# A change to a kernel

A Trainium2 kernel in Tile. Each change is traced through the code before it is run; then its result is given, and at the end why.

## The inputs

From the reference program:

~~~python
D_MODEL = 1024
BATCH = 1
SEQ = 512
DEPTH = 2
DEC_BATCH = 8
DEC_SEQ = 1
PAST_LEN = 4096
PAGE_SIZE = 128
N_EVEN = (DEPTH + 1) // 2
N_ODD = DEPTH // 2
CONV_W = 4
CHUNK = 64
EPS = 1e-6
GDN_HEADS = 8
GDN_DK = 128
GDN_DV = 128
GDN_KW = GDN_HEADS * GDN_DK
GDN_VW = GDN_HEADS * GDN_DV
GDN_CONV_DIM = 2 * GDN_KW + GDN_VW
GLA_HEADS = 4
GLA_DK = D_MODEL // 2 // GLA_HEADS
GLA_DV = D_MODEL // GLA_HEADS
GLA_KW = GLA_HEADS * GLA_DK
GLA_VW = GLA_HEADS * GLA_DV
GLA_RANK = 16
GLA_TAU = 16.0
SSD_DI = 2 * D_MODEL
SSD_P = 64
SSD_HEADS = SSD_DI // SSD_P
SSD_N = 128
SSD_G = 4
SSD_CONV_DIM = SSD_DI + 2 * SSD_G * SSD_N
EVEN_SPLITS = (GDN_KW, GDN_KW, GDN_VW, GDN_VW, GDN_HEADS, GDN_HEADS, GLA_KW, GLA_KW, GLA_VW, GLA_VW, GLA_RANK)
EVEN_IN = sum(EVEN_SPLITS)
EVEN_OUT = GDN_VW + GLA_VW
ODD_SPLITS = (SSD_DI, SSD_CONV_DIM, SSD_HEADS)
ODD_IN = sum(ODD_SPLITS)
kernel_name = 'hybrid_gdn_gla_ssd_decode_step'
_first_inputs = setup_inputs
~~~

The reference program's inputs, by name, type and shape:

~~~text
x_prompt: float32 [1, 512, 1024]
x_sample: float32 [8, 1, 1024]
state_gdn_conv: float32 [1, 8, 3, 3072]
state_gdn: float32 [1, 8, 8, 128, 128]
state_gla: float32 [1, 8, 4, 128, 256]
state_ssd_conv: float32 [1, 8, 3, 3072]
state_ssd: float32 [1, 8, 32, 64, 128]
e_pre_g: float32 [1, 1024]
e_post_g: float32 [1, 1024]
e_w_in: float32 [1, 1024, 7200]
e_conv_w: float32 [1, 4, 3072]
e_conv_b: float32 [1, 3072]
gdn_a_log: float32 [1, 8]
gdn_dt_bias: float32 [1, 8]
gdn_norm_g: float32 [1, 128]
gla_w_lr: float32 [1, 16, 512]
gla_b_lr: float32 [1, 512]
gla_norm_g: float32 [1, 256]
e_w_out: float32 [1, 2048, 1024]
o_pre_g: float32 [1, 1024]
o_post_g: float32 [1, 1024]
o_w_in: float32 [1, 1024, 5152]
ssd_conv_w: float32 [1, 4, 3072]
ssd_conv_b: float32 [1, 3072]
ssd_dt_bias: float32 [1, 32]
ssd_a_log: float32 [1, 32]
ssd_d: float32 [1, 32]
ssd_norm_g: float32 [1, 2048]
o_w_out: float32 [1, 2048, 1024]
~~~

## The kernel

This version passes the check below. Parts that the changes do not touch are left out, as marked.

~~~python
from contextlib import ExitStack
import concourse.bass as bass
import concourse.tile as tile
from concourse import mybir
from concourse._compat import with_exitstack
from concourse.masks import make_identity
F32 = mybir.dt.float32
F32R = mybir.dt.float32r
BF16 = mybir.dt.bfloat16
U8 = mybir.dt.uint8
AF = mybir.ActivationFunctionType
ALU = mybir.AluOpType
MULT, ADD, SUB, MIN, MAX, POW = ALU.mult, ALU.add, ALU.subtract, ALU.min, ALU.max, ALU.pow
P = 128
D = 1024
NK = D // P
TP = 512
NS = 8
T = TP + NS
HALF = (slice(0, 256), slice(256, T))
GROUPS = ((0, 1), (2, 3, 4))
C = 128
NC = TP // C
EPS = 1e-6
GH = 8
LH = 4
SH = 32
SG = 4
E_K, E_V, E_GG, E_B, E_A = 1024, 2048, 3072, 4096, 4104
E_LQ, E_LK, E_LV, E_LG, E_LR = 4112, 4624, 5136, 6160, 7184
O_X, O_B, O_C, O_DT = 2048, 4096, 4608, 5120
DKS = float(128 ** -0.5)
POOL_SPLIT = ((0, 8), (5, 8), (3, 8), (0, 8))
NXR = 2
PSET = ()
HEADN = 2
HEADT = ("dec", 2)
BG = 10
WARM = 17
AT = (2, 4, 6, 6, 7)
WEN = "dp"
STAGE = ("st", 4)
FINE = 0
SLOW = (3, 4)
SQD = ((0, 0), (1, 0), (2, 0), (3, 0))
SHARE = ((0, 0),(1,0), (2, 0), (3, 0), (4, 0)), ((0, 0), (2, 0))
LAST = (5, {7: ("dec", 2), 6: ("st",), 5: ("mix",)}), (4, {7: ("dec", 2), 6: ("st",)})
ALIAS = {}
# ... lines 49 to 58 left out
    state_ssd: bass.AP,
    e_pre_g: bass.AP,
    e_post_g: bass.AP,
    e_w_in: bass.AP,
    e_conv_w: bass.AP,
    e_conv_b: bass.AP,
    gdn_a_log: bass.AP,
    gdn_dt_bias: bass.AP,
    gdn_norm_g: bass.AP,
    gla_w_lr: bass.AP,
    gla_b_lr: bass.AP,
    gla_norm_g: bass.AP,
    e_w_out: bass.AP,
    o_pre_g: bass.AP,
    o_post_g: bass.AP,
    o_w_in: bass.AP,
    ssd_conv_w: bass.AP,
    ssd_conv_b: bass.AP,
    ssd_dt_bias: bass.AP,
    ssd_a_log: bass.AP,
    ssd_d: bass.AP,
    ssd_norm_g: bass.AP,
    o_w_out: bass.AP,
    y_prompt: bass.AP,
    y_sample: bass.AP,
    gdn_conv_p: bass.AP,
    gdn_p: bass.AP,
    gla_p: bass.AP,
    ssd_conv_p: bass.AP,
    ssd_p: bass.AP,
    gdn_conv_s: bass.AP,
    gdn_s: bass.AP,
    gla_s: bass.AP,
    ssd_conv_s: bass.AP,
    ssd_s: bass.AP,
):
    nc = tc.nc
    act, dve, pool, pe = nc.scalar, nc.vector, nc.gpsimd, nc.tensor
    dma = nc.sync.dma_start
    cst = ctx.enter_context(tc.tile_pool(name="cst", bufs=1))
    wrk = ctx.enter_context(tc.tile_pool(name="wrk", bufs=1))
    drm = ctx.enter_context(tc.tile_pool(name="drm", bufs=1, space=bass.MemoryType.DRAM))
    psm = ctx.enter_context(tc.tile_pool(name="psm", bufs=1, space=bass.MemoryType.PSUM))
    BUFS = {
        "raw": 2, "w": 5, "ua": 16, "ub": 16, "kq": 8, "ap": 8, "vg": 8, "f1": 4, "pre": 3, "inv": 4, "ch": 5, "of": 4, "dec": 5, "hp": 1, "tail": 1, "kqg": 2, "sg": 2,
        "st": 2, "sb": 2, "smc": 6, "smp": 4, "sms": 9, "jk": 1, "c5": 4, "c2": 1, "jd": 1, "nss": 1, "nrs": 1, "ors": 3, "smt": 1, "s1": 3, "u1": 2, "s2": 3, "smh": 6, "sp": 2, "row": 2,
    }
    npo = [0]
    phase = [0]
    PBUFS = {"pj": 2, "po": 1, "pf": 1, "pr": 2, "px": 1, "ps": 1}
    uid = [0]
    def sb(shape, dt=F32, tag="f1"):
        uid[0] += 1
        return wrk.tile(shape, dt, name=f"{tag}_{uid[0]}", tag=tag, bufs=BUFS[tag])
    def const(shape, name, dt=F32):
        return cst.tile(shape, dt, name=name)
    def bank(tag):
        uid[0] += 1
        if tag == "po":
            tag = ("po", "pf")[npo[0] % 2 if phase[0] < 2 else 0]
            npo[0] += 1
        return psm.tile([P, 512], F32, name=f"{tag}_{uid[0]}", tag=tag, bufs=PBUFS[tag])
    def scratch(shape, name):
        return drm.tile(shape, F32, name=name)
    def c4(ap):
        return ap.rearrange("p (c t) -> p c t", c=NC)
    def bc3(ap, n):
        return ap.unsqueeze(2).to_broadcast([ap.shape[0], ap.shape[1], n])
    def tt(eng, out, a, b, op):
        eng.tensor_tensor(out, a, b, op=op)
    def stt(out, a, s, b, op0, op1):
        dve.scalar_tensor_tensor(out, a, s, b, op0=op0, op1=op1)
    def chunk(c):
        return slice(c * C, (c + 1) * C)
    def chunk_sums(out, src):
        for c in range(NC):
            dve.tensor_tensor_scan(out[:, chunk(c)], ones[0:src.shape[0], :], src[:, chunk(c)], 0.0, op0=MULT, op1=ADD)
    def load_rows(main, extra, tags, between=None):
        rows = []
        for i in range(NC + 1):
            if i == 2 and between:
                between()
            src = main[i * P:(i + 1) * P, :] if i < NC else extra
            rows.append([])
            for q in range(2):
                xt = sb([P, TP], tag=tags[2 * i + q])[0:src.shape[0], :]
                dma(xt, src[:, q * TP:(q + 1) * TP])
                rows[i].append(xt)
        return rows
    def load_w(w, row0, col0):
        raw = sb([P, NK, P], tag="raw")
        dma(raw, w[row0:row0 + D, col0:col0 + P].rearrange("(k p) c -> p k c", p=P))
        return raw
    def xblock(rows, i, k):
        return rows[i][k // 4][:, (k % 4) * P:(k % 4 + 1) * P]
    ident = const([P, P], "ident")
    make_identity(nc, ident)
    ones = const([P, P], "ones")
    pool.memset(ones, 1.0)
    warm = bank("px")
    for i in range(WARM):
        pe.matmul(warm[:, 0:P], ones, ones, start=True, stop=True)
    nhalf = const([P, 64], "nhalf")
    pool.memset(nhalf, -0.5)
    phalf = const([P, 8], "phalf")
    pool.memset(phalf, 0.5)
    epsc = const([P, 1], "epsc")
    pool.memset(epsc, EPS)
    grow = sb([NK, P], tag="f1")
    first = []
    def early():
        dma(grow, e_pre_g[0].rearrange("(t f) -> t f", f=P))
        first.append(load_w(e_w_in[0], 0, E_K))
# ... lines 172 to 177 left out
    pe.transpose(gps[:, 0:NK], grow, ident[0:NK, 0:NK])
    gpre = const([P, NK], "gpre")
    act.activation(gpre, gps[:, 0:NK], AF.Copy)
    vrow = [sb([P, P], tag="f1") for _ in range(3)]
# ... lines 182 to 193 left out
    def load_wk(w, ks, col0):
        raw = sb([P, NK, P], tag="raw")
        for h in range(2):
            src = w[ks[4 * h] * P:(ks[4 * h] + 4) * P, col0:col0 + P]
            dma(raw[:, 4 * h:4 * h + 4], src.rearrange("(k p) c -> p k c", p=P))
        return raw
# ... lines 200 to 204 left out
    PJ = ["pj", "pj"]
    def split_w(raw, tag="w", parts=1, fine=None):
        out = []
        for r in range(parts):
# ... lines 209 to 211 left out
            wl = sb([P, n, P], F32R, tag="sb" if tag == "mix" else tag)
# ... lines 213 to 217 left out
            act.activation(wh, rv, AF.Copy)
            n_, m_ = POOL_SPLIT[3 if phase[0] == 0 and bg else phase[0]]
            m_ = m_ * n // NK if (nsplit[0] % 10 in PSET if PSET and phase[0] == 2 else n_ and nsplit[0] % n_ == n_ - 1) else 0
            for eng, k in ((dve, slice(0, n - m_)), (pool, slice(n - m_, n))):
                if k.start < k.stop:
# ... lines 223 to 226 left out
    def project_half(wts, rhs, b):
        ps = bank(PJ[npj[0] % len(PJ)])[:, 0:HALF[b].stop - HALF[b].start]
        npj[0] += 1
        for k in range(NK):
            uh, ul = rhs[k]
            wh, wl = wts[k]
            pe.matmul(ps, wh, uh[b], start=(k == 0), stop=False)
            pe.matmul(ps, wh, ul[b], start=False, stop=False)
            i0 = pe.matmul(ps, wl, uh[b], start=False, stop=(k == NK - 1))
        lastmm[:] = [i0.ins]
        return ps
    def project(wts, rhs):
        return [project_half(wts, rhs, b) for b in range(2)]
    def split_tile(tag):
        if tag == "u":
            return sb([P, 256], F32R, tag="ua"), sb([P, T - 256], F32R, tag="ub")
        t = sb([P, T], F32R, tag=tag)
        return t[:, HALF[0]], t[:, HALF[1]]
    def tick():
        for _ in range(BG):
            if bg and next(bg[0], None) is None:
                bg.pop(0)
    def drain():
        while bg:
            if next(bg[0], None) is None:
                bg.pop(0)
    def proj(w, col0, rhs, row0=0):
        tick()
        return project(split_w(load_w(w, row0, col0)), rhs)
    def hsl(ap, b):
        return ap[:, HALF[b]]
    def rsqrt_cols(out, ssum, scale, eps):
        pool.tensor_scalar(out, ssum, scale, eps, op0=MULT, op1=ADD)
        return pool.tensor_tensor(out, out, nhalf[0:out.shape[0], 0:out.shape[1]], op=POW)
    def norm_turn(rows, out, gain, tags, shared=False):
        ss = sb([P, NC + 1, 2], tag="nss")
        rs = sb([P, NC + 1], tag="nrs")
        u = [(split_tile("u"), split_tile(tags[k])) for k in range(NK)]
        def scales(c):
            n = P if c < NC else NS
            for q in range(2):
                if shared and q == 0:
                    junk = sb([P, TP], BF16, tag="dec")
                    dve.scalar_tensor_tensor(junk[0:n, :], rows[c][q], 1.0 / D, rows[c][q], op0=MULT, op1=MULT, accum_out=ss[0:n, c, q:q + 1])
                elif (c, q) in SQD:
                    dve.scalar_tensor_tensor(out[c][q], rows[c][q], 1.0 / D, rows[c][q], op0=MULT, op1=MULT, accum_out=ss[0:n, c, q:q + 1])
                else:
                    junk = sb([P, TP], BF16, tag="jk")
                    act.activation(junk[0:n, :], rows[c][q], AF.Square, scale=1.0 / 32.0, accum_out=ss[0:n, c, q:q + 1])
            if shared and c in SLOW:
                tt(pool, rs[0:n, c:c + 1], ss[0:n, c, 0:1], ss[0:n, c, 1:2], ADD)
                pool.tensor_scalar(rs[0:n, c:c + 1], rs[0:n, c:c + 1], 1.0, EPS, op0=MULT, op1=ADD)
            else:
                stt(rs[0:n, c:c + 1], ss[0:n, c, 0:1], EPS, ss[0:n, c, 1:2], ADD, ADD)
            norms.append(pool.tensor_tensor(rs[0:n, c:c + 1], rs[0:n, c:c + 1], nhalf[0:n, 0:1], op=POW))
        def half(b, between={}):
            for c in GROUPS[b]:
                if not (shared and b):
                    scales(c)
            for q in range(2):
                for c in GROUPS[b]:
                    dve.tensor_scalar(out[c][q], rows[c][q], rs[0:rows[c][q].shape[0], c:c + 1], None, op0=MULT)
            for k in range(NK):
                ps = bank(("po", "pr")[k % 2 if shared else b])
                for i, c in enumerate(GROUPS[b]):
                    n = P if c < NC else NS
                    pe.transpose(ps[:, i * P:i * P + n], xblock(out, c, k), ident[0:n, 0:n])
                pv = ps[:, 0:HALF[b].stop - HALF[b].start]
                uh, ul = u[k]
                i1 = act.activation(uh[b], pv, AF.Copy, scale=gain(k))
                i2 = dve.scalar_tensor_tensor(ul[b], pv, gain(k), uh[b].bitcast(F32), op0=MULT, op1=SUB)
                for f in between.get(k, ()):
# ... lines 299 to 306 left out
    WE = {"pp": (pool, pool), "dp": (dve, pool), "dd": (dve, dve), "pd": (pool, dve)}[WEN]
    half(0, between)
    xrs = [const([P, 3 + T], f"xr{i}") for i in range(NXR)]
    for xr in xrs:
        pool.memset(xr[:, 0:3], 0.0)
    xri = [0]
    sm = sb([P, T], tag="smt")
    for b in range(2):
        for i, dst in ((0, xrs[0][:, 3:3 + T]), (1, sm)):
# ... lines 316 to 321 left out
    for j, n in ((2, nv), (0, 120), (1, 120)):
        pe.transpose(vps[:, j * P:j * P + n], vrow[j][0:n, :], ident[0:n, 0:n])
    vcol = const([P, nv], "vcol")
    act.activation(vcol, vps[:, 2 * P:2 * P + nv], AF.Copy)
    vhalf = const([P, nv], "vhalf")
    act.activation(vhalf, vps[:, 2 * P:2 * P + nv], AF.Copy, scale=0.5)
    cvw = [const([P, 120], f"cvw{j}") for j in range(2)]
    for j in range(2):
        act.activation(cvw[j], vps[:, j * P:j * P + 120], AF.Copy, scale=0.5)
    start.close()
    def vec(nm, i=0, half=False):
        t = vhalf if half else vcol
        return t[:, voff[nm] + i:voff[nm] + i + 1]
    last1 = const([P, P], "last1")
    pool.memset(last1, 0.0)
    pool.affine_select(last1, last1, pattern=[[0, P]], compare_op=ALU.not_equal, fill=1.0,
                       base=-(P - 1), channel_multiplier=1)
    tri1 = const([P, P], "tri1")
    pool.memset(tri1, 1.0)
    pool.affine_select(tri1, tri1, pattern=[[1, P]], compare_op=ALU.is_ge, fill=0.0,
                       base=0, channel_multiplier=-1)
    tri = tri1.unsqueeze(1).to_broadcast([P, NC, P])
    tri8 = const([P, P], "tri8", U8)
    with tc.issue_after(norms[-1].ins):
        pool.tensor_copy(tri8, tri1)
    gsc = const([P, 4], "gsc")
    pool.memset(gsc, 0.0)
    dma(gsc[32:40, 0:1], gdn_dt_bias.rearrange("o h -> h o"))
    dma(gsc[32:40, 1:2], gdn_a_log.rearrange("o h -> h o"))
    dma(gsc[0:32, 2:3], ssd_dt_bias.rearrange("o h -> h o"))
    dma(gsc[0:32, 3:4], ssd_a_log.rearrange("o h -> h o"))
    drow = const([P, SH], "drow")
    dma(drow, ssd_d.to_broadcast([P, SH]))
    dcol = const([P, 16], "dcol")
    for hh in range(2):
        pool.tensor_copy(dcol[hh * 64:(hh + 1) * 64, :], drow[hh * 64:(hh + 1) * 64, hh:SH:2])
    def conv_history(state, cw, name):
        hp = sb([P, 24, NS], tag="hp")
        for g in range(3):
            rows = sb([24, D], tag="st")
            dma(rows, state[0, :, :, g * D:(g + 1) * D].rearrange("b i f -> (b i) f"))
            ps = bank("ps")
# ... lines 364 to 366 left out
            dst = hp[:, g * 8:(g + 1) * 8, :]
            tmp = sb([P, 8, NS], tag="sms")
            for i in range(3):
                w = bc3(cw[:, i * 24 + g * 8:i * 24 + (g + 1) * 8], NS)
# ... lines 371 to 377 left out
    def conv(halves, j, cw, hp, tail, dst):
        xr = xrs[xri[0] % NXR]
        xri[0] += 1
        a = bank("pf") if phase[0] == 2 else sb([P, TP], tag="f1")
        for b in range(2) if halves else ():
            act.activation(hsl(xr[:, 3:3 + T], b), halves[b], AF.Copy)
        act.activation(a, xr[:, 3:3 + TP], AF.Identity, scale=cw[:, 72 + j:73 + j], bias=cw[:, 96 + j:97 + j])
        act.activation(tail[:, :, j], halves[1][:, 253:264] if halves else xr[:, TP:TP + 11], AF.Copy)
        for i in range(3):
            stt(a, xr[:, i:i + TP], cw[:, i * 24 + j:i * 24 + j + 1], a, MULT, ADD)
        th = sb([P, TP], tag="f1")
        act.activation(th, a, AF.Tanh)
        stt(dst[:, 0:TP], th, 1.0, a, ADD, MULT)
    def conv_samples(tail, cw, hp, j0, n, step, dst):
        js = slice(j0, j0 + step * (n - 1) + 1, step)
        a = sb([P, n, NS], tag="sms")
        tt(pool, a, tail[:, 3:11, js].rearrange("p b j -> p j b"), bc3(cw[:, 72:96][:, js], NS), MULT)
        tt(pool, a, a, hp[:, js, :], ADD)
        th = sb([P, n, NS], tag="sms")
        act.activation(th, a, AF.Tanh)
        tt(pool, th, th, a, MULT)
        tt(pool, dst, th, a, ADD)
    def conv_states(tail, hist, out_p, out_s):
        dma(out_s[0, :, 0:2, :], hist[0, :, 1:3, :])
        for c0, n in ((0, 3), (3, 4), (7, 4)):
            ps = bank("ps")
            pe.transpose(ps[0:n * 24, 0:P], tail[:, c0:c0 + n].rearrange("p c t -> p (c t)"), ident)
            rows = sb([n * 24, P], tag="row")
            act.activation(rows, ps[0:n * 24, 0:P], AF.Copy)
            if c0 == 0:
                dma(out_p[0, 0].rearrange("c (t f) -> (c t) f", f=P), rows)
            else:
                for c in range(n):
                    dma(out_s[0, c0 - 3 + c, 2, :].rearrange("(t f) -> t f", f=P), rows[c * 24:(c + 1) * 24, :])
    def gate(halves, g=None):
        g = g or sb([P, T], tag="vg")
        th = sb([P, T], tag="f1")
        for b in range(2) if halves else ():
            act.activation(hsl(g, b), halves[b], AF.Copy)
        act.activation(th, g, AF.Tanh, scale=0.5)
        stt(g, th, 1.0, g, ADD, MULT)
        return g
# ... lines 420 to 432 left out
    def log_sigmoid(z_, tag):
        e_ = sb([P, T], tag=tag)
        w_ = sb([P, T], tag=tag)
        stt(e_, z_, -1.0, z_, MULT, MIN)
        act.activation(e_, e_, AF.Exp)
        dve.tensor_scalar(w_, e_, 1.0, None, op0=ADD)
        stt(e_, w_, -1.0, e_, ADD, SUB)
        act.activation(w_, w_, AF.Ln)
        tt(pool, w_, w_, e_, SUB)
        stt(z_, z_, 0.0, w_, MIN, SUB)
    wlr = sb([P, TP], tag="c2")
# ... lines 444 to 460 left out
    sbc = sb([P, 2, GH, NS], tag="c5")
    dma(sbc, sdr.unsqueeze(0).to_broadcast([P, 2, GH, NS]))
    ps = bank("pr")
# ... lines 464 to 471 left out
    ps = bank("pr")
# ... lines 473 to 493 left out
    osm = sb([P, 16, NS], tag="c5")
# ... lines 495 to 497 left out
    skq = sb([P, GH, NS, 2], tag="c5")
    svg = sb([P, 2, GH, NS], tag="c5")
# ... lines 500 to 503 left out
        rb = sb([P, TP], tag="pre")
# ... lines 505 to 508 left out
        act.activation(dm, dm, AF.Exp, scale=-1.0)
# ... lines 510 to 521 left out
        ssk = sb([P, NC], tag="smp")
        rec = sb([P, NC], tag="smp")
        junk = sb([P, C], BF16, tag="jd")
# ... lines 525 to 543 left out
    def gdn_qk(h):
        kq[h] = sb([P, T], tag="kq"), sb([P, T], tag="kq")
        for m, col in ((0, E_K), (1, 0)):
            conv(proj(e_w_in[0], col + h * P, u0) if h + m else None, (8 if m == 0 else 0) + h, cvw[0], hpe, taile, kq[h][m])
        gdn_matrices(h)
    def gdn_blocks(h0):
        n = 64
        ub = sb([P, 32, 32], tag="st")[0:n]
        dma(ub, udr[h0:h0 + 4].rearrange("h c b j t -> (h c b) j t"))
        mb = sb([P, 32, 32], tag="st")[0:n]
# ... lines 554 to 556 left out
        tmpb = sb([P, 32, 32], tag="sb")[0:n]
# ... lines 558 to 575 left out
        ps = bank("px")[:, 0:256].rearrange("p (c t) -> p c t", c=NC)
# ... lines 577 to 582 left out
        ps = bank("px")[:, 0:256].rearrange("p (c t) -> p c t", c=NC)
# ... lines 584 to 593 left out
        ps = bank("px")[:, 0:256].rearrange("p (c t) -> p c t", c=NC)
# ... lines 595 to 598 left out
        ps = bank("px")[:, 0:256].rearrange("p (c t) -> p c t", c=NC)
# ... lines 600 to 604 left out
    def gdn_chain(heads):
# ... lines 606 to 618 left out
            sos.append(sb([P, NC], tag="smc"))
# ... lines 620 to 630 left out
                us.append(sb([P, C], tag="u1"))
# ... lines 632 to 635 left out
                sn = sb([P, C], tag="s1")
# ... lines 637 to 643 left out
                junk = sb([P, 256], BF16, tag="jk")[:, 0:C]
                act.activation(junk, pos[i][:, cs], AF.Square, accum_out=sos[i][:, c:c + 1])
        for i, (h, vT, g) in enumerate(heads):
            dma(gdn_p[0, 0, h], ss[i])
            r = sb([P, NC], tag="smc")
# ... lines 649 to 659 left out
            else:
                kept[h] = of
    def gdn_samples(h0):
        hs = slice(h0, h0 + 4)
        n = 4 * NS
# ... lines 665 to 667 left out
        sq = sb([P, 3, 4, NS], tag="sms")
# ... lines 669 to 671 left out
        ps = bank("ps")
        pe.matmul(ps[:, 0:3 * n], ones, sq.rearrange("p a h b -> p (a h b)"), start=True, stop=True)
        rk = sb([P, 3, 4, NS], tag="sms")
# ... lines 675 to 679 left out
        kn = sb([P, 4, NS], tag="sms")
        tt(dve, kn, kv, rk[:, 0], MULT)
        er = sb([P, 4, NS], tag="sms")
        tt(dve, er, seg[:, hs], rk[:, 0], MULT)
        oo = sb([P, 4, NS], tag="sms")
# ... lines 685 to 688 left out
            st = sb([P, NS, C], tag="st")
# ... lines 690 to 694 left out
            rows = sb([P, 256], tag="row")
# ... lines 696 to 701 left out
            uu = sb([P, NS], tag="sms")
# ... lines 703 to 705 left out
            t2 = sb([P, NS], tag="sms")
# ... lines 707 to 711 left out
            ur = sb([NS, 256], tag="row")
# ... lines 713 to 715 left out
            ubc = sb([P, NS, C], tag="sb")
# ... lines 717 to 722 left out
        ps = bank("ps")
        pe.matmul(ps[:, 0:n], ones, sq[:, 0].rearrange("p h b -> p (h b)"), start=True, stop=True)
        rr = sb([P, n], tag="sms")
# ... lines 726 to 738 left out
        b_ = sb([P, TP], tag="dec")
# ... lines 740 to 748 left out
        em = sb([P, NC], tag="smc")
        al = sb([P, NC], tag="smc")
        el = sb([P, NC], tag="smc")
# ... lines 752 to 754 left out
        las = sb([P, NS], tag="smc")
        act.activation(las, la[:, TP:T], AF.Exp)
        return e1, e2, em, al, el, las
    def gla_head(h, dec):
# ... lines 759 to 773 left out
        q_ = sb([P, T], tag="kqg")
        k_ = sb([P, T], tag="kqg")
# ... lines 776 to 785 left out
        ps = bank("pr")
# ... lines 787 to 790 left out
        ps = bank("pr")
# ... lines 792 to 796 left out
        so = sb([P, NC], tag="smc")
        s_ = None
        pos = []
        for c in range(NC):
# ... lines 801 to 805 left out
                sp = sb([P, 256], tag="sp")
# ... lines 807 to 811 left out
            sn = sb([P, 256], tag="s2")
            act.activation(sn, pd[:, 0:256], AF.Copy, scale=el[:, c:c + 1])
            if c:
                stt(sn, s_, al[:, c:c + 1], sn, MULT, ADD)
            for s in range(2):
                es = slice(s * P, (s + 1) * P)
                pe.matmul(po[:, es], pm[:, c, :], vtok[s][:, c, :], start=True, stop=(c == 0))
                if c:
                    pe.matmul(po[:, es], q_[:, cs], sp[:, es], start=False, stop=True)
            s_ = sn
            junk = sb([P, 256], BF16, tag="jk")
            act.activation(junk, po, AF.Square, accum_out=so[:, c:c + 1])
        dma(gla_p[0, 0, h], s_)
        r = sb([P, NC], tag="smc")
        rsqrt_cols(r, so, 1.0 / 256.0, EPS)
        on = [sb([P, NC, C], tag="ch") for _ in range(2)]
# ... lines 828 to 831 left out
        for s in range(2):
# ... lines 833 to 835 left out
            for c in range(NC):
                pe.transpose(pt[:, chunk(c)], on[s][:, c, :], ident)
            of = sb([P, T], tag="of")[:, 0:TP]
            stt(of, pt, vec("glag", s, True), g[:, 0:TP], MULT, MULT)
            dma(odr[8 + 2 * h + s], of)
        ps = bank("ps")
        for s in range(2):
            pe.transpose(ps[0:NS, s * P:(s + 1) * P], sg[:, 2 + s], ident)
        vr = sb([NS, 256], tag="row")
        act.activation(vr, ps[0:NS, 0:256], AF.Copy)
        vd = scratch([NS, 256], f"vd{h}")
        dma(vd, vr)
        qs = sb([P, 2, NS], tag="sms")
        tt(pool, qs[:, 0], sg[:, 0], las, MULT)
        tt(pool, qs[:, 1], sg[:, 0], sg[:, 1], MULT)
        ps = bank("ps")
        pe.matmul(ps[:, 0:NS], ones, qs[:, 1], start=True, stop=True)
        qk = sb([P, NS], tag="sms")
        act.activation(qk, ps[:, 0:NS], AF.Copy)
        pq = bank("ps")
        for hb in range(2):
            b0 = hb * 4
            st = sb([P, 4, 256], tag="st")
            dma(st, state_gla[0, b0:b0 + 4, h].rearrange("b d e -> d b e"))
            for b in range(4):
                pe.matmul(pq[b * 32:b * 32 + 32, hb * 256:hb * 256 + 256],
                          qs[:, 0, b0 + b:b0 + b + 1].to_broadcast([P, 32]), st[:, b, :], start=True, stop=True)
            vb = sb([P, 4, 256], tag="sb")
            dma(vb, vd[b0:b0 + 4].unsqueeze(0).to_broadcast([P, 4, 256]))
            for b in range(4):
                act.activation(st[:, b, :], st[:, b, :], AF.Copy, scale=las[:, b0 + b:b0 + b + 1])
                stt(st[:, b, :], vb[:, b, :], sg[:, 1, b0 + b:b0 + b + 1], st[:, b, :], MULT, ADD)
            dma(gla_s[0, b0:b0 + 4, h].rearrange("b d e -> d b e"), st)
        os_ = sb([P, 2, NS], tag="sms")
        rows = sb([P, TP], tag="sb")
        act.activation(rows, pq, AF.Copy)
# ... lines 872 to 874 left out
        act.activation(os_.rearrange("p s (r b) -> p r s b", r=2), pq.rearrange("p (r s b x) -> p r s b x", r=2, s=2, x=32)[:, :, :, :, 0], AF.Copy)
        qv = sb([P, 2, NS], tag="sms")
        tt(pool, qv, sg[:, 2:4], qk.unsqueeze(1).to_broadcast([P, 2, NS]), MULT)
        tt(pool, os_, os_, qv, ADD)
        sq = sb([P, 2, NS], tag="sms")
        tt(pool, sq, os_, os_, MULT)
        ps = bank("ps")
        for s in range(2):
            pe.matmul(ps[:, 0:NS], ones, sq[:, s, :], start=(s == 0), stop=(s == 1))
        rr = sb([P, NS], tag="sms")
        dve.tensor_scalar(rr, ps[:, 0:NS], 1.0 / 256.0, EPS, op0=MULT, op1=ADD)
        tt(pool, rr, rr, nhalf[:, 0:NS], POW)
        tt(pool, os_, os_, rr.unsqueeze(1).to_broadcast([P, 2, NS]), MULT)
        tt(pool, os_, os_, sg[:, 4:6], MULT)
        tt(pool, osm[:, 8 + 2 * h:10 + 2 * h], os_, bc3(vhalf[:, voff["glag"]:voff["glag"] + 2], NS), MULT)
    def gdn_pair(h0):
        heads = []
        for h in (h0, h0 + 1):
            vT = sb([P, T], tag="vg")
            g = conv_gate(e_w_in[0], (E_V + h * P, E_GG + h * P), u0, 16 + h, cvw[0], hpe, taile, vT, h == GH - 1)
            pool.tensor_copy(svg[:, 1, h], g[:, TP:T])
            heads.append((h, vT, g))
        gdn_chain(heads)
    def gdn_front(w):
        for h in range(4 * w, 4 * w + 4):
            if h == 4 * w + 2:
                dec = gla_decay(2 * w)
            gdn_qk(h)
        bg.append(gdn_blocks(4 * w))
        gla_head(2 * w, dec)
        drain()
# ... lines 906 to 920 left out
    lastsp = []
    def load_rhs(dr, smp, ks, tags, stage, m):
        rhs = [(split_tile(tags[j][0]), split_tile(tags[j][1])) for j in range(NK)]
        for b in range(2):
            n = HALF[b].stop - HALF[b].start
            for j in range(0, NK, m):
                k = ks[j]
                if k in kept:
                    for i in range(m) if b else ():
                        pool.tensor_copy(kept[k + i][:, TP:T], smp[:, k + i, :])
                    xs = [hsl(kept[k + i], b) for i in range(m)]
                else:
                    x_ = sb([P, m, 256 + NS], tag=stage)
                    dma(x_[:, :, 0:256], dr[k:k + m, :, b * 256:(b + 1) * 256].rearrange("k p t -> p k t"))
                    if b:
                        pool.tensor_copy(x_[:, :, 256:256 + NS], smp[:, k:k + m, :])
                    xs = [x_[:, i, 0:n] for i in range(m)]
                for i in range(m):
# ... lines 939 to 944 left out
        return rhs
    def out_project(w, dr, smp, ks, gname, rtags, ptags, mid, add, ltags, share, last, done):
        late, lates = last
        part = []
        rhs = load_rhs(dr, smp, ks[0], rtags[0], *STAGE)
        with tc.issue_after(lastsp[0]), tc.issue_after(lastsp[1]):
            mid()
        wts = {}
        for i, b in [(i, b) for b in range(2) for i in range(2)] + [(i, b) for i in range(2, NK) for b in range(2)]:
# ... lines 954 to 956 left out
            act.activation(part[i][b], project_half(wts[i], rhs, b), AF.Copy)
        rhs = load_rhs(dr, smp, ks[1], rtags[1], "dec", 2)
        rows = add()
        acc = sb([P, T], tag="ch")
        rs = sb([P, NC + 1], tag="ors")
        low, obs, wts, sqs, ogs, sums = {}, {}, {}, {}, {}, {}
        def column_sums(ps, at, src, b):
            for c in GROUPS[b]:
                n = P if c < NC else NS
                pe.matmul(ps[0:n, at + c:at + c + 1], src[:, c * P:c * P + n], ones[:, 0:1], start=True, stop=True)
        def parts_of(b):
            return ((P, slice(2 * b, 2 * b + 2)), (NS, slice(NC, NC + 1)))[0:1 + b]
        for i, b in [(i, b) for i in range(NK - late) for b in range(2)] + [(i, b) for b in range(2) for i in range(NK - late, NK)]:
# ... lines 970 to 974 left out
            if i % 4 == 0:
                for c in GROUPS[b]:
                    obs[c] = bank(("po", "po", "pr", "pr", "ps")[c])
            hv = project_half(wts[i], rhs, b)
            o = part[i][b]
            tt(dve, o, o, hv, ADD)
            act.activation(hsl(sqs[i], b), o, AF.Square)
            act.activation(hsl(ogs[i], b), o, AF.Copy, scale=vec(gname, i))
            for c in GROUPS[b]:
                n = P if c < NC else NS
                pe.transpose(obs[c][0:n, (i % 4) * P:(i % 4 + 1) * P], ogs[i][:, c * P:c * P + n], ident)
            if 0 < i < NK - late and b == 1:
                tt(pool, acc, acc, sqs[i], ADD)
            elif NK - late <= i < NK - 1:
# ... lines 989 to 994 left out
            if i == NK - 2:
                ps = bank("px")
                sums[b] = ps, sb([P, NC + 1], tag="ors")
                column_sums(ps, 0, acc, b)
                for n, cs in parts_of(b):
                    dve.tensor_scalar(sums[b][1][0:n, cs], ps[0:n, cs], 1.0 / D, EPS, op0=MULT, op1=ADD)
            if i == NK - 1:
                ps, base = sums[b]
                column_sums(ps, 8, sqs[i], b)
                for n, cs in parts_of(b):
                    stt(rs[0:n, cs], ps[0:n, cs.start + 8:cs.stop + 8], 1.0 / D, base[0:n, cs], MULT, ADD)
                    tt(pool, rs[0:n, cs], rs[0:n, cs], nhalf[0:n, cs], POW)
                for q in range(2):
                    for c in GROUPS[b]:
                        n = P if c < NC else NS
                        if (c, q) in share:
                            act.activation(low[c], low[c], AF.Copy, scale=rs[0:n, c:c + 1])
                            tt(pool, rows[c][0], low[c], rows[c][0], ADD)
                        else:
                            stt(rows[c][q], obs[c][0:n, :] if q else low[c], rs[0:n, c:c + 1], rows[c][q], MULT, ADD)
                done(b, rows, low)
    hdr = scratch([T, D], "hdr")
    def next_layer(b, rows, low):
        for c in GROUPS[b]:
            n = P if c < NC else NS
            nrm[c][0] = low[c]
            for q in range(2):
                dma(hdr[c * P:c * P + n, q * TP:(q + 1) * TP], rows[c][q])
        turn(b, rows)
    RT = ["pre"] * 3 + ["inv"] * 4 + ["of"] * 3
    nrm = [[None, None] for c in range(NC + 1)]
    turns = []
    def turn(b, rows):
        if not turns:
            for c in range(NC + 1):
                n = P if c < NC else NS
                nrm[c][1] = sb([P, TP], tag="ap")[0:n, :]
            turns.append(norm_turn(rows, nrm, lambda k: vec("opre", k), ["u"] * (NK - 1) + ["smt"]))
        turns[0][1](b)
    hpo = []
    def after_gdn():
        gdn_samples(4)
        conv_states(taile, state_gdn_conv, gdn_conv_p, gdn_conv_s)
        hpo.append(conv_history(state_ssd_conv, cvw[1], "hpo"))
    phase[0] = 1
    out_project(e_w_out[0], odr, osm, ((0, 1, 2, 3, 8, 9, 10, 11), (4, 5, 6, 7, 12, 13, 14, 15)), "epost",
                ([("u", "u")] * NK, [("kq", "ap")] * 4 + [("vg", "vg")] * 4), ["kq"] * 4 + ["ap"] * 4,
                after_gdn, lambda: load_rows(x_prompt[0], x_sample[:, 0, :], RT),                ["kq"] * 4 + ["of"], SHARE[0], LAST[0], next_layer)
    u1 = turns[0][0]
    PJ.append("px")
    phase[0] = 2
    hpo = hpo[0]
    nsplit[0] = HEADN
    wsm1 = sb([P, NK, P], tag="raw")
    pool.memset(wsm1, 0.0)
    dma(wsm1[:, :, 0:32], o_w_in[0, :, O_DT:O_DT + 32].rearrange("(k p) c -> p k c", p=P))
    z2 = sb([P, T], tag="ch")
    za = sb([P, T], tag="ch")
    wts = [split_w(wsm1), split_w(load_w(o_w_in[0], 0, O_B)), split_w(load_w(o_w_in[0], 0, O_C), *HEADT)]
    for b in range(2):
        for i in range(3):
            ph = project_half(wts[i], u1, b)
            if i == 0:
                dve.tensor_scalar(hsl(z2, b), ph, gsc[:, 2:3], -1.0, op0=ADD, op1=MULT)
            else:
                act.activation(hsl(xrs[(xri[0] + i - 1) % NXR][:, 3:3 + T], b), ph, AF.Copy)
    log_sigmoid(z2, "pre")
    sd = sb([P, T], tag="ch")
    ea1 = const([P, 1], "ea1")
    with tc.issue_after(i1.ins):
        act.activation(ea1, gsc[:, 3:4], AF.Exp)
    pool.memset(sd, 0.0)
    dve.tensor_scalar(sd[0:32, :], z2[0:32, :], -1.0, None, op0=MULT)
    dve.tensor_scalar(za[0:32, :], z2[0:32, :], ea1[0:32, :], None, op0=MULT)
    chunk_sums(sd[32:64, 0:TP], za[0:32, 0:TP])
    act.activation(sd[32:64, TP:T], za[0:32, TP:T], AF.Exp)
    ldr = scratch([SH, TP], "ldr")
    dma(ldr, sd[32:64, 0:TP])
    s2d = scratch([2, 2, 16, NS], "s2d")
    for m in range(2):
        for hh in range(2):
            dma(s2d[hh, m], sd[m * 32 + hh:m * 32 + 32:2, TP:T])
    lay1 = sb([P, TP], tag="c2")
    sc2 = lay1[:, 256:512].rearrange("p (m j b) -> p m j b", m=2, j=16)
    for hh in range(2):
        dma(sc2[hh * 64:(hh + 1) * 64], s2d[hh].unsqueeze(0).to_broadcast([64, 2, 16, NS]))
    ps = bank("pr")
    for c in range(NC):
        pe.transpose(ps[:, chunk(c)], sd[:, chunk(c)], ident)
    dtl = lay1[:, 0:256].rearrange("p (c h) -> p c h", c=NC)
    act.activation(dtl, c4(ps)[:, :, 0:64], AF.Copy)
    lamc = dtl[:, :, 32:64]
    ps = bank("pr")
    pe.matmul(ps[:, 0:256], last1, dtl.rearrange("p c h -> p (c h)"), start=True, stop=True)
    pv = ps[:, 0:256].rearrange("p (c h) -> p c h", c=NC)[:, :, 32:64]
    slast = sb([P, NC, SH], tag="c5")
    xdc = sb([P, NC, SH], tag="c5")
    act.activation(slast, pv, AF.Exp)
    tt(dve, xdc, pv, lamc, SUB)
    act.activation(xdc, xdc, AF.Exp)
    tailo = sb([P, 11, 24], tag="tail")
    ysm = sb([P, 16, NS], tag="c5")
    zsm = sb([P, 16, NS], tag="c5")
    def sample_norm(g):
        gs = slice(4 * g - 4, 4 * g + 4)
        tt(pool, ysm[:, gs], ysm[:, gs], zsm[:, gs], MULT)
        sq = sb([P, 2, 4, NS], tag="sms")
        yv = ysm[:, gs].rearrange("p (g j) b -> p g j b", g=2)
        tt(pool, sq, yv, yv, MULT)
        sr = sb([P, 2, NS], tag="sms")
        dve.reduce_sum(sr, sq.rearrange("p g j b -> p g b j"), axis=mybir.AxisListType.X)
        ps = bank("ps")
        pe.matmul(ps[:, 0:16], ones, sr.rearrange("p g b -> p (g b)"), start=True, stop=True)
        rr = sb([P, 16], tag="sms")
        dve.tensor_scalar(rr, ps[:, 0:16], 0.25 / 512.0, EPS, op0=MULT, op1=ADD)
        tt(pool, rr, rr, nhalf[:, 0:16], POW)
        tt(pool, yv, yv, rr.rearrange("p (g b) -> p g b", g=2).unsqueeze(2).to_broadcast([P, 2, 4, NS]), MULT)
        v0 = voff["ssdg"] + 4 * g - 4
        tt(pool, ysm[:, gs], ysm[:, gs], bc3(vhalf[:, v0:v0 + 8], NS), MULT)
    left = []
    def ssd_group(g):
        bcm = [sb([P, T], tag="kq") for _ in range(2)]
        for m, col in ((0, O_B), (1, O_C)):
            conv(proj(o_w_in[0], col + g * P, u1) if g else None, 16 + 4 * m + g, cvw[1], hpo, tailo, bcm[m])
        b_, c_ = bcm
        ps = bank("pr")
        for c in range(NC):
            pe.transpose(ps[:, chunk(c)], b_[:, chunk(c)], ident)
        btk = sb([P, NC, C], tag="kqg")
        act.activation(btk, c4(ps), AF.Copy)
        ps = bank("po")
        for c in range(NC):
            pe.matmul(ps[:, chunk(c)], b_[:, chunk(c)], c_[:, chunk(c)], start=True, stop=True)
        cbm = sb([P, NC, C], tag="kqg")
        tt(dve, cbm, c4(ps), tri, MULT)
        bcs = sb([P, 2, NS], tag="sms")
        conv_samples(tailo, cvw[1], hpo, 16 + g, 2, 4, bcs)
        ps = bank("ps")
        for m in range(2):
            pe.transpose(ps[0:NS, m * P:(m + 1) * P], bcs[:, m], ident)
        br = sb([NS, 256], tag="row")
        act.activation(br, ps[0:NS, 0:256], AF.Copy)
        bd = scratch([2, NS, P], f"bd{g}")
        for m in range(2):
            dma(bd[m], br[:, m * P:(m + 1) * P])
        bcb = [[sb([P, 4, P], tag="inv") for _ in range(2)] for _ in range(2)]
        for m in range(2):
            for q in range(2):
                dma(bcb[m][q], bd[m:m + 1, 4 * q:4 * q + 4].to_broadcast([P, 4, P]))
        bc = sb([P, NS], tag="sms")
        tt(pool, bc, bcs[:, 0], bcs[:, 1], MULT)
        ps = bank("ps")
        pe.matmul(ps[:, 0:NS], ones, bc, start=True, stop=True)
        bcv = sb([P, NS], tag="smh")
        act.activation(bcv, ps[:, 0:NS], AF.Copy)
        xds = sb([P, 4, NS], tag="smh")
        ysr = sb([P, 4, NS], tag="smh")
        def sample_x(p):
            gs = slice(4 * g + 2 * p, 4 * g + 2 * p + 2)
            xs = sb([P, 2, NS], tag="sms")
            conv_samples(tailo, cvw[1], hpo, gs.start, 2, 1, xs)
            xd_ = xds[:, 2 * p:2 * p + 2]
            tt(pool, xd_, xs, sc2[:, 0, gs], MULT)
            tt(pool, xs, xs, bc3(dcol[:, gs], NS), MULT)
            xb = sb([P, 2, NS], tag="sms")
            tt(pool, xb, xd_, bcv.unsqueeze(1).to_broadcast([P, 2, NS]), MULT)
            tt(pool, ysm[:, gs], xs, xb, ADD)
        def sample_state(j):
            pr = 4 * g + j
            st = sb([P, NS, P], tag="st")
            dma(st, state_ssd[0, :, 2 * pr:2 * pr + 2].rearrange("b h p n -> (h p) b n"))
            tmp = sb([P, NS, P], tag="sb")
            for q in range(2):
                tt(pool, tmp[:, 4 * q:4 * q + 4], bcb[1][q], st[:, 4 * q:4 * q + 4], MULT)
            dve.reduce_sum(ysr[:, j], tmp, axis=mybir.AxisListType.X)
            tmp = sb([P, NS, P], tag="sb")
            for q in range(2):
                tt(pool, tmp[:, 4 * q:4 * q + 4], bcb[0][q], bc3(xds[:, j, 4 * q:4 * q + 4], P), MULT)
            for b in range(NS):
                act.activation(st[:, b], st[:, b], AF.Copy, scale=sc2[:, 1, pr, b:b + 1])
            tt(dve, st, st, tmp, ADD)
            dma(ssd_s[0, :, 2 * pr:2 * pr + 2].rearrange("b h p n -> (h p) b n"), st)
            if j == 3:
                gs = slice(4 * g, 4 * g + 4)
                ya = sb([P, 4, NS], tag="sms")
                tt(pool, ya, ysr, sc2[:, 1, gs], MULT)
                tt(pool, ysm[:, gs], ysm[:, gs], ya, ADD)
                if g % 2 == 1:
                    sample_norm(g)
        def samples(j):
            if g < SG - 1:
                sample_state(j)
            else:
                left.append(lambda: sample_state(j))
        yt, xd, gts = [], [], []
        for j in range(4):
            pr = 4 * g + j
            h0 = 2 * pr
            x_ = sb([P, T], tag="kq")
            gt = conv_gate(o_w_in[0], (O_X + pr * P, pr * P), u1, pr, cvw[1], hpo, tailo, x_, pr == 15)
            pool.tensor_copy(zsm[:, pr], gt[:, TP:T])
            gts.append(gt)
            if j % 2 == 1:
                sample_x(j // 2)
            if j > 1:
                samples(j - 2)
            ps = bank("pr")
            for c in range(NC):
                pe.transpose(ps[:, chunk(c)], x_[:, chunk(c)], ident)
            sh = [P, NC, 2, 64]
            xdt = sb([P, NC, 2, 64], tag="ch")
            px = ps.rearrange("p (c h e) -> p c h e", c=NC, h=2)
            na = 4 if j == 3 else 0
            for c in range(na):
                for hh in range(2):
                    act.activation(xdt[:, c, hh], px[:, c, hh], AF.Copy, scale=dtl[:, c, h0 + hh:h0 + hh + 1])
            if na < NC:
                tt(dve, xdt[:, na:], px[:, na:], dtl[:, na:, h0:h0 + 2].unsqueeze(3).to_broadcast([P, NC - na, 2, 64]), MULT)
            xd.append(sb([P, NC, P], tag="ap"))
            tt(pool, xd[j].rearrange("p c (h e) -> p c h e", h=2), xdt,
               xdc[:, :, h0:h0 + 2].unsqueeze(3).to_broadcast(sh), MULT)
            po = bank("po")
            rbs = []
            for hh in range(2):
                h = h0 + hh
                rb = sb([P, TP], tag="dec")
                rbs.append(rb)
                dma(rb, ldr[h:h + 1, :].to_broadcast([P, TP]))
                for c in range(NC):
                    act.activation(rb[:, chunk(c)], rb[:, chunk(c)], AF.Relu, scale=-1.0, bias=lamc[:, c, h:h + 1])
                act.activation(rb, rb, AF.Exp, scale=-1.0)
                tt(dve, c4(rb), c4(rb), cbm, MULT)
            for c in range(NC):
                for hh in range(2):
                    pe.matmul(po[hh * 64:hh * 64 + 64, chunk(c)], xdt[:, c, hh, :], rbs[hh][:, chunk(c)], start=True, stop=True)
            yt.append(sb([P, T], tag="of"))
            y = yt[j][:, 0:TP]
            stt(y, x_[:, 0:TP], dcol[:, pr:pr + 1], po, MULT, ADD)
        for j in (2, 3):
            samples(j)
        hs = []
        s_ = None
        h0 = 8 * g
        for c in range(NC):
            ps = bank("pr")
            for j in range(4):
                pe.matmul(ps[:, j * P:(j + 1) * P], btk[:, c, :], xd[j][:, c, :], start=True, stop=True)
            sn = sb([P, 512], tag="ap")
            if c:
                sh = [P, 8, 64]
                tt(pool, sn.rearrange("p (h e) -> p h e", h=8), s_.rearrange("p (h e) -> p h e", h=8),
                   slast[:, c, h0:h0 + 8].unsqueeze(2).to_broadcast(sh), MULT)
                tt(dve, sn, sn, ps, ADD)
            else:
                act.activation(sn, ps, AF.Copy)
            s_ = sn
            hs.append(sn)
        ps = bank("pr")
        for j in range(4):
            pe.transpose(ps[:, j * P:(j + 1) * P], s_[:, j * P:(j + 1) * P], ident)
        so = sb([P, 4, P], tag="ch")
        act.activation(so, ps.rearrange("p (j n) -> p j n", j=4), AF.Copy)
        dma(ssd_p[0, 0, h0:h0 + 8].rearrange("(j h) p n -> (h p) j n", h=2), so)
        acc = sb([P, TP], tag="ch")
        for j in range(4):
            pr = 4 * g + j
            y = yt[j][:, 0:TP]
            gt = gts[j]
            el = sb([P, TP], tag="pre")
            for hh in range(2):
                dma(el[hh * 64:hh * 64 + 64, :], ldr[2 * pr + hh:2 * pr + hh + 1, :].to_broadcast([64, TP]))
            act.activation(el, el, AF.Exp)
            pi = bank(("po", "pr")[j % 2])
            for c in range(1, NC):
                pe.matmul(pi[:, chunk(c)], hs[c - 1][:, j * P:(j + 1) * P], c_[:, chunk(c)], start=True, stop=True)
            tt(dve, pi[:, C:TP], pi[:, C:TP], el[:, C:TP], MULT)
            tt(dve, y[:, C:TP], y[:, C:TP], pi[:, C:TP], ADD)
            tt(pool if j == 3 else dve, y, y, gt[:, 0:TP], MULT)
            if j == 0:
                act.activation(acc, y, AF.Square)
            else:
                sq = sb([P, TP], tag="ch")
                act.activation(sq, y, AF.Square)
                tt(pool, acc, acc, sq, ADD)
        ps = bank("ps")
        for c in range(NC):
            pe.matmul(ps[:, c:c + 1], acc[:, chunk(c)], ones[:, 0:1], start=True, stop=True)
        rc = sb([P, NC], tag="smc")
        dve.tensor_scalar(rc, ps[:, 0:NC], 0.25 / 512.0, EPS, op0=MULT, op1=ADD)
        tt(pool, rc, rc, nhalf[:, 0:NC], POW)
        dg = sb([P, NC, C], tag="dec")
        tt(dve, dg, ident.unsqueeze(1).to_broadcast([P, NC, C]), bc3(rc, C), MULT)
        rs = bank("ps")
        for c in range(NC):
            pe.matmul(rs[:, chunk(c)], ones, dg[:, c, :], start=True, stop=True)
        for j in range(4):
            y = yt[j][:, 0:TP]
            stt(y, y, vec("ssdg", 4 * g + j, True), rs, MULT, MULT)
            if g < SG - 1:
                dma(ydr[4 * g + j], y)
            else:
                kept[4 * g + j] = yt[j]
    ydr = scratch([16, P, TP], "ydr")
    for g in range(SG):
        ssd_group(g)
    def after_ssd():
        for f in left:
            f()
        conv_states(tailo, state_ssd_conv, ssd_conv_p, ssd_conv_s)
    def finish(b, rows, low):
        for c in GROUPS[b]:
            dst = y_prompt[0, c * P:(c + 1) * P, :] if c < NC else y_sample[:, 0, :]
            for q in range(2):
                dma(dst[:, q * TP:(q + 1) * TP], rows[c][q])
    phase[0] = 1
    out_project(o_w_out[0], ydr, ysm, (range(NK), range(NK, 2 * NK)), "opost",
                ([("u", "u")] * NK, [("kq", "ap")] * NK), ["vg"] * NK,
                after_ssd, lambda: load_rows(hdr[0:TP], hdr[TP:T], RT), ["vg"] * 4 + ["of"], SHARE[1], LAST[1], finish)
_INS = [
    "x_prompt", "x_sample", "state_gdn_conv", "state_gdn", "state_gla", "state_ssd_conv", "state_ssd",
    "e_pre_g", "e_post_g", "e_w_in", "e_conv_w", "e_conv_b", "gdn_a_log", "gdn_dt_bias", "gdn_norm_g",
    "gla_w_lr", "gla_b_lr", "gla_norm_g", "e_w_out", "o_pre_g", "o_post_g", "o_w_in", "ssd_conv_w", "ssd_conv_b",
    "ssd_dt_bias", "ssd_a_log", "ssd_d", "ssd_norm_g", "o_w_out",
]
_OUTS = [
    (1, 512, 1024), (8, 1, 1024),
    (1, 1, 3, 3072), (1, 1, 8, 128, 128), (1, 1, 4, 128, 256), (1, 1, 3, 3072), (1, 1, 32, 64, 128),
    (1, 8, 3, 3072), (1, 8, 8, 128, 128), (1, 8, 4, 128, 256), (1, 8, 3, 3072), (1, 8, 32, 64, 128),
]
def kernel(**inputs):
    import numpy as _np
    import concourse.bacc as _bacc
    import concourse.tile as _tile
    from concourse import mybir as _mybir
    from concourse.bass_utils import run_bass_kernel_spmd as _run
    nc = _bacc.Bacc("TRN2", target_bir_lowering=False, num_devices=1, dynamic_dma_scratch_size=1024)
    arrays, args = {}, []
    for name in _INS:
        a = _np.ascontiguousarray(inputs[name])
        arrays[f"in_{name}_dram"] = a
        args.append(nc.dram_tensor(f"in_{name}_dram", a.shape, _mybir.dt.from_np(a.dtype), kind="ExternalInput").ap())
    for i, shape in enumerate(_OUTS):
        args.append(nc.dram_tensor(f"out_{i}_dram", shape, F32, kind="ExternalOutput").ap())
# ... lines 1338 to 1342 left out
~~~

## The check

Each version is built for the chip and then run in the instruction-level simulator with its race detector on. The run must end, and the outputs must be finite and agree with the reference within bounds. A version can fail by a data race, a semaphore race, a deadlock, NaN or inf, wrong values, a read of memory that it has not written, or a refusal by the build. The simulator fills memory that was never written with NaN and refuses most reads of bytes that still belong to an earlier tile. Tile gives a tile its slot at its first write; tiles of one tag take their slots in the order in which the code first writes them, while other ready work may be reordered; a deadlock over slots is found when the kernel is built. The race detector takes semaphore waits and drains, with what follows from them, as order. Queue order serves between TensorE's matmuls and transposes, except in the row-tile case below; on another engine it does not order a compute instruction's write after an earlier compute instruction's read, whatever the distance. It also counts as data races, when nothing orders them, two engines on one PSUM bank and 32-partition quadrant, reads included; two matmuls from different row tiles of one tiling mode into one bank and quadrant; and two Pool instructions in which different Q7 cores both read or both write the same 16 partitions, the cores being counted from each operand's start partition. A wait on an engine's compute instruction covers its earlier compute instructions. Most reads of SBUF or PSUM bytes last written under another tensor's name are refused, padding included.

## Change 1, to the kernel above

~~~diff
--- before.py
+++ after.py
@@ -101,7 +101,7 @@
     psm = ctx.enter_context(tc.tile_pool(name="psm", bufs=1, space=bass.MemoryType.PSUM))
     BUFS = {
         "raw": 2, "w": 5, "ua": 16, "ub": 16, "kq": 8, "ap": 8, "vg": 8, "f1": 4, "pre": 3, "inv": 4, "ch": 5, "of": 4, "dec": 5, "hp": 1, "tail": 1, "kqg": 2, "sg": 2,
-        "st": 2, "sb": 2, "smc": 6, "smp": 4, "sms": 9, "jk": 1, "c5": 4, "c2": 1, "jd": 1, "nss": 1, "nrs": 1, "ors": 3, "smt": 1, "s1": 3, "u1": 2, "s2": 3, "smh": 6, "sp": 2, "row": 2,
+        "st": 2, "sb": 2, "smc": 6, "smp": 4, "sms": 9, "jk": 1, "c5": 5, "c2": 1, "jd": 1, "nss": 1, "nrs": 1, "ors": 3, "smt": 1, "s1": 3, "u1": 2, "s2": 3, "smh": 6, "sp": 2, "row": 2,
     }
     npo = [0]
     phase = [0]
@@ -114,6 +114,10 @@
         return cst.tile(shape, dt, name=name)
     def bank(tag):
         uid[0] += 1
+        if tag == "ps" and phase[0] == 2:
+            tag = "pr"
+        if tag == "pc":
+            tag = "ps"
         if tag == "po":
             tag = ("po", "pf")[npo[0] % 2 if phase[0] < 2 else 0]
             npo[0] += 1
@@ -1092,6 +1096,11 @@
     act.activation(slast, pv, AF.Exp)
     tt(dve, xdc, pv, lamc, SUB)
     act.activation(xdc, xdc, AF.Exp)
+    nlam = sb([P, NC, SH], tag="c5")
+    act.activation(nlam, lamc, AF.Copy, scale=-1.0)
+    xdl = const([P, NC, 8], "xdl")
+    tt(pool, xdl.rearrange("p c (g h) -> p c g h", g=SG), xdc.rearrange("p c (g h) -> p c g h", g=SG)[:, :, :, 6:8],
+       dtl[:, :, 0:32].rearrange("p c (g h) -> p c g h", g=SG)[:, :, :, 6:8], MULT)
     tailo = sb([P, 11, 24], tag="tail")
     ysm = sb([P, 16, NS], tag="c5")
     zsm = sb([P, 16, NS], tag="c5")
@@ -1122,11 +1131,10 @@
             pe.transpose(ps[:, chunk(c)], b_[:, chunk(c)], ident)
         btk = sb([P, NC, C], tag="kqg")
         act.activation(btk, c4(ps), AF.Copy)
-        ps = bank("po")
-        for c in range(NC):
-            pe.matmul(ps[:, chunk(c)], b_[:, chunk(c)], c_[:, chunk(c)], start=True, stop=True)
-        cbm = sb([P, NC, C], tag="kqg")
-        tt(dve, cbm, c4(ps), tri, MULT)
+        cbm = c4(bank("pc"))
+        for c in range(NC):
+            pe.matmul(cbm[:, c, :], b_[:, chunk(c)], c_[:, chunk(c)], start=True, stop=True)
+        tt(dve, cbm, cbm, tri, MULT)
         bcs = sb([P, 2, NS], tag="sms")
         conv_samples(tailo, cvw[1], hpo, 16 + g, 2, 4, bcs)
         ps = bank("ps")
@@ -1211,8 +1219,12 @@
             if na < NC:
                 tt(dve, xdt[:, na:], px[:, na:], dtl[:, na:, h0:h0 + 2].unsqueeze(3).to_broadcast([P, NC - na, 2, 64]), MULT)
             xd.append(sb([P, NC, P], tag="ap"))
-            tt(pool, xd[j].rearrange("p c (h e) -> p c h e", h=2), xdt,
-               xdc[:, :, h0:h0 + 2].unsqueeze(3).to_broadcast(sh), MULT)
+            if j == 3:
+                tt(dve, xd[j].rearrange("p c (h e) -> p c h e", h=2), px,
+                   xdl[:, :, 2 * g:2 * g + 2].unsqueeze(3).to_broadcast(sh), MULT)
+            else:
+                tt(pool, xd[j].rearrange("p c (h e) -> p c h e", h=2), xdt,
+                   xdc[:, :, h0:h0 + 2].unsqueeze(3).to_broadcast(sh), MULT)
             po = bank("po")
             rbs = []
             for hh in range(2):
@@ -1221,9 +1233,8 @@
                 rbs.append(rb)
                 dma(rb, ldr[h:h + 1, :].to_broadcast([P, TP]))
                 for c in range(NC):
-                    act.activation(rb[:, chunk(c)], rb[:, chunk(c)], AF.Relu, scale=-1.0, bias=lamc[:, c, h:h + 1])
-                act.activation(rb, rb, AF.Exp, scale=-1.0)
-                tt(dve, c4(rb), c4(rb), cbm, MULT)
+                    act.activation(rb[:, chunk(c)], rb[:, chunk(c)], AF.Exp, bias=nlam[:, c, h:h + 1])
+                stt(c4(rb), c4(rb), 1.0, cbm, MIN, MULT)
             for c in range(NC):
                 for hh in range(2):
                     pe.matmul(po[hh * 64:hh * 64 + 64, chunk(c)], xdt[:, c, hh, :], rbs[hh][:, chunk(c)], start=True, stop=True)
@@ -1284,7 +1295,7 @@
         tt(pool, rc, rc, nhalf[:, 0:NC], POW)
         dg = sb([P, NC, C], tag="dec")
         tt(dve, dg, ident.unsqueeze(1).to_broadcast([P, NC, C]), bc3(rc, C), MULT)
-        rs = bank("ps")
+        rs = bank("po")
         for c in range(NC):
             pe.matmul(rs[:, chunk(c)], ones, dg[:, c, :], start=True, stop=True)
         for j in range(4):
~~~

### Trace

1. The hunks in order.
- `"c5"` goes from 4 to 5 buffers.
- `bank`: `"ps"` becomes `"pr"` while `phase[0] == 2`, and `"pc"` becomes `"ps"`.
- New `nlam` (tag `c5`, [P,4,32]) and constant `xdl` ([P,4,8]), the latter written by Pool.
- `cbm` moves from SBUF tag `kqg` to a PSUM bank, masked in place by the Vector engine.
- For `j == 3`, `xd[j]` is made by the Vector engine from `px` and `xdl`, not by Pool from `xdt`.
- Relu, Exp, multiply becomes Exp with bias `nlam`, then `stt(..., 1.0, cbm, MIN, MULT)`.
- `rs` moves from `"ps"` to `"po"`.

2. Space. Each printed `c5` tile is 512 bytes per partition: `slast` 4·32·4, `ysm` 16·8·4, `skq` 8·8·2·4. One more slot is 512 bytes and `xdl` is 128, so growth is 640 bytes. The total cannot be formed with lines left out, and the growth is small. PSUM counts stay 2+1+1+2+1+1 = 8 banks.

3. Does the `c5` rotation stall? First writes in layer one are four or more printed tiles (`sbc`, `osm`, `skq`, `svg`). Layer two writes `slast`, `xdc`, `nlam`, then `zsm` (at j = 0) and `ysm` (at `sample_x(0)`). These five live together through all groups, and there are now exactly five slots. With four, `nlam` would have pushed the last of them into a wait for one of the other four. The old holders end earlier: `osm` is last read by `load_rhs` of the first `out_project`, and `sbc`, `skq`, `svg` by the even-layer work. No printed `c5` tile follows `zsm`. Five fit five.

4. Mapping in `bank`. `"pc"` is tested after the `"ps"` test, so a `"pc"` call gives `"ps"` and is not redirected to `"pr"`. `PBUFS["ps"]` is 1. In phase 2 every other `bank("ps")` (the `br` transposes, `bc` sum, `sample_norm`, `acc` sums) goes to `"pr"`, so `cbm` is alone on the `ps` bank. The deferred `sample_state(3)` of g = 3 runs in `after_ssd` with `phase[0] = 1`, so its `sample_norm` and `conv_states` take `"ps"`. The last `cbm` reader, the `stt` of g = 3, j = 3, hh = 1, does not depend on those.

5. Can `"pr"` with two slots deadlock? Its holders in group g: `btk` transposes (read by ScalarE), `br` transposes (ScalarE), `bc` sum (ScalarE), per-j x transposes (Vector or ScalarE), four state products (Vector or ScalarE), `so`, `pi` for odd j, `acc` sums (Vector). Each is filled by TensorE and drained by a reader that needs no later TensorE product through `pr`. For j = 3 the x bank is now also read by the `xd[3]` write, which needs an `ap` slot. Per group `ap` takes 4 `xd` and 4 `sn`, 8 in all with 8 slots. `xd[3]` of g = 1 takes the slot of `xd[3]` of g = 0, whose last readers are the state matmuls of g = 0, already ahead on TensorE. In g = 0 the earlier `ap` holders are layer-one tiles such as `nrm[c][1]`, finished before `u1` is complete. No cycle.

6. Does `rs` in `"po"` collide? Calls in `"po"` per group: formerly `cbm` plus four `po` plus two `pi`; now four `po`, two `pi` and `rs`. The count is unchanged, so `npo[0]` parity after the layer is the same. Slot before `rs`: `pi` of j = 2, last read by `tt(dve, y[:, C:TP], ..., pi...)`. `dg`, the operand of `rs`, needs `rc` from the `acc` sums and nothing from `po` later than `pi` of j = 2. The next `po` of group g+1 waits for four `stt` of `rs`. Closed.

7. `cbm` in PSUM. Four matmuls write `cbm[:, c, :]`, 128 fp32 columns each, 512 columns = one bank, each with `start=True`. A later start clears the bits of the bank, not data, and nothing accumulates, so the four products stand. `tt(dve, cbm, cbm, tri, MULT)` reads one PSUM input and one SBUF input and writes fp32 in place over the same elements. The Trainium skill's PSUM page permits a 4-byte Vector write and at most one PSUM tensor input. In `stt(c4(rb), c4(rb), 1.0, cbm, MIN, MULT)` only `cbm` is PSUM. Both operand sets are legal.

8. Does another engine meet that bank? TensorE for g+1 writes a new tile of tag `ps` only after the release, which depends on all eight Vector readers of g. Vector write then Vector read is a tracked dependency on one tile. No ScalarE instruction names `cbm`. The removed SBUF `cbm` leaves `kqg` only to `btk` in this phase, which loosens a wait.

9. `px` at j = 3 now has two engines reading one bank: ScalarE for `xdt` (`na = 4`) and Vector for `xd[3]`. Could the reads overlap and count as a bank race? Both go through the same PSUM tile, and Tile's bank tracking orders any same-bank pair of two engines within one tensor, reads included. The same form stands at `slast` (ScalarE reads `pv`) and `tt(dve, xdc, pv, lamc, SUB)`. The tracker's ordering closes this.

10. `xdl` values. Source slice `(g h)` with g = 4, h = 8, taking 6:8, gives heads 8g+6 and 8g+7, stored at 2g and 2g+1. At j = 3, `h0 = 2(4g+3) = 8g+6`: g = 0 gives 6, g = 2 gives 22, g = 3 gives 30. The read `xdl[:, :, 2*g:2*g+2]` matches. Content: `xdc`·dt, where `dtl[:, :, 0:32]` are rows 0–31 of `sd` transposed, which hold dt. So px·dt·xdc equals the old `xdt`·`xdc`. Shapes: `px` [P,4,2,64], broadcast [P,4,2,64]. `xdl` is written after the `Exp` on `xdc`; Pool touches SBUF only, and all operands start at partition 0.

11. Decay. Old: exp(-relu(lam_s - lam_t)) = min(exp(lam_t - lam_s), 1). New: `nlam = -lamc`, Exp(rb + nlam) = exp(lam_t - lam_s), then min with 1. `h` indexes `nlam` 0..31 as `lamc` did. `nlam` is a [P,1] fp32 bias, written for all 4·32 columns before the loops. Algebra is equal.

12. Overflow. For t < s the exponent is positive, since `lam` is a running sum of `za` = -dt·exp(a_log). With dt·A averaging 0.7 over 127 steps it would pass 88 and Exp would give inf. Then min(inf, 1) = 1 and 1 times `cbm` = 0, finite; multiplication follows the clamp, so no inf·0 arises. Outputs stay finite. Whether an intermediate inf occurs depends on `ssd_a_log` and `ssd_dt_bias` values, which are not printed, and whether it would be refused is not settled by the text either. For t ≥ s the exponent is at most 0.

13. Neighbours. The per-chunk Exp calls write in place on `rb` after the DMA, and the Vector `stt` follows them by data. `dec` rotation is unchanged: two `rb` per j and one `dg` per group.

14. Weighing. No slot, bank, operand or value fault was found. The riskiest new access is the shared read of `px` by ScalarE and Vector, closed by per-tensor bank ordering. The riskiest value is the unclamped Exp, whose inf would be removed by the MIN before any product. The forecast is a pass, with an intermediate inf as the residual risk.

Verdict before the run: it passes the check (chance of passing: 77 in 100).

### Result

The version produced NaN or inf.

~~~text
NonfiniteError: dt.float32@dec_1659_9202_set:[[512, 128], [1, 128]]_acted has 38 nonfinite elements, 0.23193359375%
~~~

## Trying a fix

Step 12 named this fault. `dec_1659` is an `rb`; its 128-by-128 view with row step 512 is one `chunk(c)`, and 38 of 16384 elements are 0.23193359375%. The Exp's own write is refused, so the clamp must precede it: cap `rb` at `lamc`.

~~~diff
--- before.py
+++ after.py
@@ -1234,4 +1234,5 @@
                 dma(rb, ldr[h:h + 1, :].to_broadcast([P, TP]))
                 for c in range(NC):
+                    dve.tensor_scalar(rb[:, chunk(c)], rb[:, chunk(c)], lamc[:, c, h:h + 1], None, op0=MIN)
                     act.activation(rb[:, chunk(c)], rb[:, chunk(c)], AF.Exp, bias=nlam[:, c, h:h + 1])
                 stt(c4(rb), c4(rb), 1.0, cbm, MIN, MULT)
~~~

With `rb` capped at `lamc` and `nlam` its exact negative, every exponent is at most 0, so Exp stays finite and equals the old decay. The later `MIN` with 1.0 becomes harmless. No tile or bank is added; the Vector engine gains four in-place instructions per head, tracked through `rb`. The residual risk is a bank race or wrong value elsewhere in the change that the early stop hid. Chance of passing: 88 in 100.

The patched version passed the check.

The run confirms that capping `rb` at `lamc` before the Exp removes the nonfinite write and that the outputs agree within bounds; the patched version was not run on a chip. The patch cures the fault and keeps `nlam`, the single Exp per chunk and the PSUM `cbm`. It gives up the Vector engine's single pass per head: four clamping instructions are added, and the later `MIN` with 1.0 is now redundant.

## Why change 1 failed

The check lists "NaN or inf" among the failures, and the message shows how it is applied: the ScalarE output is judged before `stt(..., 1.0, cbm, MIN, MULT)` clamps it. Before the change, Relu kept the argument of Exp from passing 0.

By the code's arithmetic only the checker objects: MIN turns inf into 1, and `tri` has already zeroed `cbm` there. The failing version was not run on a chip.

The trace in hindsight. Step 12 found the overflow and the threshold, and wrote that whether an intermediate inf would be refused "is not settled by the text either". That is fair to the printed check, which requires finite outputs and lists "NaN or inf" without saying where; the message settles it. The weighing in step 14 went wrong: it rested on an Exp "whose inf would be removed by the MIN before any product", which protects the outputs only, and left the intermediate inf as a residual risk.

The trace also treated the size of the exponent as open and let that favour a pass. The values of `ssd_a_log` and `ssd_dt_bias` are indeed not printed. Yet its own figure, an average step of 0.7 over 127 steps, is modest for a product of a softplus and an exponential. Step 11's algebra holds for the final decay, also where Exp overflows, since the minimum of inf and 1 is 1; it does not bound the intermediate value.

Of the deciding steps, 4, 7 and 10 hold: the patched version keeps the bank mapping, the PSUM `cbm` and `xdl` as they were. Two lists are short, without effect on the result: step 5 omits the `sample_norm` sum, which takes a `pr` bank in g = 1, and step 8's eight Vector readers of `cbm` leave out the masking `tt`, which also reads it.

To carry over. When a clamp moves from before an exponential to after it, bound the unclamped argument over every element that the exponential is computed for, masked entries included, and in fp32 compare it with about 88.7. This check refuses an intermediate inf even if a later MIN and mask would remove it.
